# Gated-linear-attention chunk loop rebuilt with one PSUM tile per head parity, a block-diagonal recurrent state and a new split of PSUM banks

A Trainium2 kernel in Tile, reviewed for correctness before it was run.

## The reference

~~~python
import math
import jax, jax.numpy as jnp
from jax import lax
import numpy as np
D_MODEL = 1024
BATCH = 1
SEQ = 2048
DEPTH = 1
GLA_WIDTH = D_MODEL // 2
DIFF_WIDTH = D_MODEL - GLA_WIDTH
GLA_HEADS = 4
GLA_DV = GLA_WIDTH // GLA_HEADS
GLA_DK = GLA_DV // 2
GLA_QK = GLA_HEADS * GLA_DK
GLA_GATE_RANK = 16
GLA_GATE_NORM = 16.0
GLA_CHUNK = 64
DIFF_HEADS = 4
DIFF_DV = DIFF_WIDTH // DIFF_HEADS
DIFF_DQK = DIFF_DV // 2
DIFF_QK = DIFF_HEADS * 2 * DIFF_DQK
Q_BLOCK = 128
ROPE_THETA = 10000.0
D_FF = 4 * D_MODEL
EPS = 1e-6
N_ADA = 6
PROJ_SIZES = (GLA_QK, GLA_QK, GLA_WIDTH, GLA_GATE_RANK, GLA_WIDTH, DIFF_QK, DIFF_QK, DIFF_WIDTH)
PROJ_WIDTH = sum(PROJ_SIZES)
kernel_name = "hybrid_gla_diffattn_parallel_block"
def rms_norm(t, g):
    tf = t.astype(jnp.float32)
    y = tf * lax.rsqrt(jnp.mean(tf * tf, axis=-1, keepdims=True) + EPS)
    return (y * g.astype(jnp.float32)).astype(t.dtype)
def rope_tables(positions, dim):
    inv_freq = 1.0 / (ROPE_THETA ** (jnp.arange(0, dim, 2, dtype=jnp.float32) / dim))
    ang = positions.astype(jnp.float32)[..., None] * inv_freq
    return jnp.cos(ang), jnp.sin(ang)
def apply_rope(t, cos, sin):
    half = t.shape[-1] // 2
    t1 = t[..., :half].astype(jnp.float32)
    t2 = t[..., half:].astype(jnp.float32)
    return jnp.concatenate([t1 * cos - t2 * sin, t2 * cos + t1 * sin], axis=-1).astype(t.dtype)
def to_heads(t, n_heads):
    b, s, _ = t.shape
    return t.reshape(b, s, n_heads, -1).transpose(0, 2, 1, 3)
def from_heads(t):
    b, h, s, d = t.shape
    return t.transpose(0, 2, 1, 3).reshape(b, s, h * d)
def gla_chunked(q, k, v, g_log):
    bsz, nh, seq, dk = q.shape
    dv = v.shape[-1]
    n_chunks = seq // GLA_CHUNK
    def chunked(t):
        return t.astype(jnp.float32).reshape(bsz, nh, n_chunks, GLA_CHUNK, t.shape[-1]).transpose(2, 0, 1, 3, 4)
    causal = jnp.tril(jnp.ones((GLA_CHUNK, GLA_CHUNK), dtype=bool))[:, :, None]
    def step(state, inp):
        qc, kc, vc, gc = inp
        b = jnp.cumsum(gc, axis=-2)
        o_inter = jnp.einsum('bhcd,bhde->bhce', qc * jnp.exp(b), state)
        rel = b[:, :, :, None, :] - b[:, :, None, :, :]
        decay = jnp.exp(jnp.where(causal, rel, -jnp.inf))
        scores = jnp.einsum('bhid,bhjd,bhijd->bhij', qc, kc, decay)
        o_intra = jnp.einsum('bhij,bhje->bhie', scores, vc)
        b_last = b[:, :, -1:, :]
        new_state = jnp.exp(b_last[:, :, 0, :])[..., None] * state + \
            jnp.einsum('bhcd,bhce->bhde', kc * jnp.exp(b_last - b), vc)
        return new_state, o_inter + o_intra
    state0 = jnp.zeros((bsz, nh, dk, dv), jnp.float32)
    _, o = lax.scan(step, state0, (chunked(q), chunked(k), chunked(v), chunked(g_log)))
    return o.transpose(1, 2, 0, 3, 4).reshape(bsz, nh, seq, dv).astype(v.dtype)
def diff_attention(q, k, v, lam):
    seq = q.shape[3]
    scale = DIFF_DQK ** -0.5
    vf = v.astype(jnp.float32)
    outs = []
    for blk in range(seq // Q_BLOCK):
        q0, q1 = blk * Q_BLOCK, (blk + 1) * Q_BLOCK
        qb = q[:, :, :, q0:q1]
        kb = k[:, :, :, :q1]
        s = jnp.einsum('bhmqd,bhmkd->bhmqk', qb, kb).astype(jnp.float32) * scale
        mask = (q0 + jnp.arange(Q_BLOCK))[:, None] >= jnp.arange(q1)[None, :]
        p = jax.nn.softmax(jnp.where(mask, s, -jnp.inf), axis=-1)
        p_diff = p[:, :, 0] - lam * p[:, :, 1]
        outs.append(jnp.einsum('bhqk,bhkd->bhqd', p_diff, vf[:, :, :q1]))
    return jnp.concatenate(outs, axis=2).astype(v.dtype)
def hybrid_mixer(h, cos5, sin5, w_in, gate_w, gate_b, gla_norm, lq1, lk1, lq2, lk2,
                 diff_norm, w_out, lambda_init):
    bsz, seq, _ = h.shape
    proj = h @ w_in
    offsets = np.cumsum(PROJ_SIZES)[:-1].tolist()
    g_q, g_k, g_v, g_lr, g_og, d_q, d_k, d_v = jnp.split(proj, offsets, axis=-1)
    gq = to_heads(g_q, GLA_HEADS) * (GLA_DK ** -0.5)
    gk = to_heads(g_k, GLA_HEADS)
    gv = to_heads(g_v, GLA_HEADS)
    g_log = jax.nn.log_sigmoid((g_lr @ gate_w + gate_b).astype(jnp.float32)) / GLA_GATE_NORM
    g_log = to_heads(g_log, GLA_HEADS)
    go = gla_chunked(gq, gk, gv, g_log)
    go = from_heads(rms_norm(go, gla_norm)) * jax.nn.silu(g_og)
    def qk_heads(t):
        return t.reshape(bsz, seq, DIFF_HEADS, 2, DIFF_DQK).transpose(0, 2, 3, 1, 4)
    dq = apply_rope(qk_heads(d_q), cos5, sin5)
    dk = apply_rope(qk_heads(d_k), cos5, sin5)
    dv = to_heads(d_v, DIFF_HEADS)
    lam = jnp.exp(jnp.sum(lq1.astype(jnp.float32) * lk1.astype(jnp.float32))) \
        - jnp.exp(jnp.sum(lq2.astype(jnp.float32) * lk2.astype(jnp.float32))) + lambda_init
    do = diff_attention(dq, dk, dv, lam)
    do = from_heads(rms_norm(do, diff_norm) * (1.0 - lambda_init))
    return jnp.concatenate([go, do], axis=-1) @ w_out
def setup_inputs(seed: int = 0) -> dict:
    key = jax.random.key(seed)
    ks = jax.random.split(key, 24)
    f32 = jnp.float32
    def nrm(k, shape, scale):
        return jax.random.normal(k, shape, f32) * scale
    def gain(k, shape):
        return 1.0 + 0.02 * jax.random.normal(k, shape, f32)
    offsets = jax.random.randint(ks[2], (BATCH, 1), 0, 1024, dtype=jnp.int32)
    positions = offsets + jnp.arange(SEQ, dtype=jnp.int32)[None, :]
    return {
        "x": nrm(ks[0], (BATCH, SEQ, D_MODEL), 1.0),
        "c": nrm(ks[1], (BATCH, D_MODEL), 1.0),
        "positions": positions,
        "ada_w": nrm(ks[3], (DEPTH, D_MODEL, N_ADA * D_MODEL), D_MODEL ** -0.5),
        "ada_b": nrm(ks[4], (DEPTH, N_ADA * D_MODEL), 0.02),
        "pre_norm_mix": gain(ks[5], (DEPTH, D_MODEL)),
        "post_norm_mix": gain(ks[6], (DEPTH, D_MODEL)),
        "w_in": nrm(ks[7], (DEPTH, D_MODEL, PROJ_WIDTH), D_MODEL ** -0.5),
        "gla_gate_w": nrm(ks[8], (DEPTH, GLA_GATE_RANK, GLA_QK), GLA_GATE_RANK ** -0.5),
        "gla_gate_b": nrm(ks[9], (DEPTH, GLA_QK), 0.1),
        "gla_norm": gain(ks[10], (DEPTH, GLA_DV)),
        "lambda_q1": nrm(ks[11], (DEPTH, DIFF_DQK), 0.1),
        "lambda_k1": nrm(ks[12], (DEPTH, DIFF_DQK), 0.1),
        "lambda_q2": nrm(ks[13], (DEPTH, DIFF_DQK), 0.1),
        "lambda_k2": nrm(ks[14], (DEPTH, DIFF_DQK), 0.1),
        "diff_norm": gain(ks[15], (DEPTH, DIFF_DV)),
        "w_out": nrm(ks[16], (DEPTH, D_MODEL, D_MODEL), D_MODEL ** -0.5),
        "pre_norm_mlp": gain(ks[17], (DEPTH, D_MODEL)),
        "post_norm_mlp": gain(ks[18], (DEPTH, D_MODEL)),
        "w_up": nrm(ks[19], (DEPTH, D_MODEL, D_FF), D_MODEL ** -0.5),
        "w_down": nrm(ks[20], (DEPTH, D_FF, D_MODEL), D_FF ** -0.5),
    }
def reference(x, c, positions, ada_w, ada_b, pre_norm_mix, post_norm_mix, w_in, gla_gate_w,
              gla_gate_b, gla_norm, lambda_q1, lambda_k1, lambda_q2, lambda_k2, diff_norm,
              w_out, pre_norm_mlp, post_norm_mlp, w_up, w_down):
    cos, sin = rope_tables(positions, DIFF_DQK)
    cos5, sin5 = cos[:, None, None], sin[:, None, None]
    c_act = jax.nn.silu(c)
    for l in range(DEPTH):
        lambda_init = 0.8 - 0.6 * math.exp(-0.3 * l)
        ada = c_act @ ada_w[l] + ada_b[l]
        sh_a, sc_a, gt_a, sh_m, sc_m, gt_m = [a[:, None, :] for a in jnp.split(ada, N_ADA, axis=-1)]
        h = rms_norm(x, pre_norm_mix[l]) * (1.0 + sc_a) + sh_a
        y = hybrid_mixer(h, cos5, sin5, w_in[l], gla_gate_w[l], gla_gate_b[l], gla_norm[l],
                         lambda_q1[l], lambda_k1[l], lambda_q2[l], lambda_k2[l], diff_norm[l],
                         w_out[l], lambda_init)
        x = x + gt_a * rms_norm(y, post_norm_mix[l])
        h = rms_norm(x, pre_norm_mlp[l]) * (1.0 + sc_m) + sh_m
        y = jnp.square(jax.nn.relu(h @ w_up[l])) @ w_down[l]
        x = x + gt_m * rms_norm(y, post_norm_mlp[l])
    return x
_drawn_inputs = setup_inputs
def setup_inputs(seed=0):
    import zlib
    import numpy as np
    out = dict(_drawn_inputs(seed))
    spreads = {}
    factors = {'pre_norm_mix': 3.6,
     'post_norm_mix': 4.775,
     'gla_norm': 6.727,
     'lambda_k1': 4.77,
     'lambda_q2': 5.39,
     'lambda_k2': 7.916,
     'diff_norm': 8.0,
     'pre_norm_mlp': 5.91,
     'post_norm_mlp': 6.343}
    for name, (base, spread) in spreads.items():
        noise = np.random.default_rng([zlib.crc32(name.encode()), seed]).standard_normal(out[name].shape)
        drawn = base * np.exp(spread * noise) if base else spread * noise
        out[name] = __import__('jax').numpy.asarray(drawn.astype(out[name].dtype))
    for name, factor in factors.items():
        out[name] = (out[name] * factor).astype(out[name].dtype)
    return out
~~~

## The kernel before

This version failed with a data race:

~~~text
PsumBankConflict: PSUM bank conflict (core 0): PE WRITE(sps_1552) and the earlier PE WRITE(sps_1552) both use PSUM bank 5, partitions 0-31, and nothing orders them: the earlier instruction is PE instruction #887 and engine PE is only synchronized with PE instructions through #812. PSUM collision: two Tensor Engine matmuls from different row tiles (stationary operands at SBUF partitions 0 and 64, tiling mode 64x128) write the same PSUM bank quadrant (partitions 0-127 and 0-127) without ordering. The PE array runs different row tiles of one tiling mode concurrently; on trn2 this is NRT error 1004 (PSUM_COLLISION) at 4 or more fp32 columns per matmul and silently wrong sums at 1-2 columns. Order the two with a semaphore wait, or put them on different banks. (neuron-cc's scheduler fences such pairs, in a pass concourse does not run; Tile serializes the accesses to each PSUM bank.)
Prior Instruction I-1553 :  PE Matmult out=[dt.float32@sps_1552_set:[[512, 128], [1, 128]]] in=[dt.float32@qd_518_set:[[512, 64], [1, 128]], dt.float32@kd_519_set:[[512, 64], [1, 128]]] start_tensor_calc=True stop_tensor_calc=True tile_size=(64, 128) tile_position=(0, 0) 
Current Instruction I-1554 :  PE Matmult out=[dt.float32@sps_1552_set+128:[[512, 128], [1, 128]]] in=[dt.float32@qd_518_set+32768:[[512, 64], [1, 128]], dt.float32@kd_519_set+32768:[[512, 64], [1, 128]]] start_tensor_calc=True stop_tensor_calc=True tile_size=(64, 128) tile_position=(64, 0) 
~~~

Parts that the change does not touch are left out, as marked.

~~~python
import math
from contextlib import ExitStack
import concourse.bass as bass
import concourse.tile as tile
from concourse import mybir
from concourse.masks import make_identity
from concourse._compat import with_exitstack
F32 = mybir.dt.float32
F32R = mybir.dt.float32r
BF16 = mybir.dt.bfloat16
I32 = mybir.dt.int32
AF = mybir.ActivationFunctionType
ALU = mybir.AluOpType
AX = mybir.AxisListType
PSUM = bass.MemoryType.PSUM
DRAM = bass.MemoryType.DRAM
P = 128
S = 2048
D = 1024
NK = D // P
NH = 4
DFF = 4096
EPS = 1e-6
NT = S // 512
NTOK = S // P
LAM_INIT = 0.8 - 0.6 * math.exp(-0.3 * 0)
GNORM = 16.0
NEG = -3.0e38
# ... lines 29 to 31 left out
MAGIC = 12582912.0
PI_LO = 3.1415925
@with_exitstack
def tile_hybrid_block(
    ctx, tc, x, c, pos, inv_freq, ada_w, ada_b, ada_g, pre_mix, post_mix, w_in, w_lr,
    gate_w, gate_b, gla_norm, lams, diff_norm, w_out, pre_mlp, post_mlp, w_up, w_down, out,
):
    nc = tc.nc
    dram = ctx.enter_context(tc.tile_pool(name="dram", bufs=1, space=DRAM))
    const = ctx.enter_context(tc.tile_pool(name="const", bufs=1))
    kS = [dram.tile([2, P, S], F32, name=f"kS{h}") for h in range(NH)]
    qS = [dram.tile([2, P, S], F32, name=f"qS{h}") for h in range(NH)]
    vS = [dram.tile([P, NTOK, 2, P], F32, name=f"vS{h}") for h in range(NH)]
    gvS = [dram.tile([P, 512], F32, name=f"gvS{i}") for i in range(NTOK)]
    sogS = [dram.tile([P, NH, P], F32, name=f"sogS{i}") for i in range(NTOK)]
    mixS = [dram.tile([P, 2 * NH, 2, P], F32, name=f"mixS{i}") for i in range(NTOK)]
    gtS = [dram.tile([1, D], F32, name=f"gtS{i}") for i in range(2)]
    x1S = [dram.tile([P, D], F32, name=f"x1S{i}") for i in range(NTOK)]
    ident = const.tile([P, P], F32, name="ident")
    make_identity(nc, ident)
    ones = const.tile([P, P], F32, name="ones")
    nc.vector.memset(ones, 1.0)
    tri = const.tile([P, P], F32, name="tri")
    nc.gpsimd.memset(tri, 1.0)
    nc.gpsimd.affine_select(out=tri, in_=tri, pattern=[[1, P]], compare_op=ALU.is_ge, fill=0.0,
                            base=0, channel_multiplier=-1)
    cst = const.tile([P, 4], F32, name="cst")
# ... lines 59 to 63 left out
    cols = const.tile([P, 48], F32, name="cols")
    nc.sync.dma_start(cols, ada_b)
    ccol = const.tile([P, NK], F32, name="ccol")
    nc.sync.dma_start(ccol, c)
    prem = const.tile([P, 2, NK], F32, name="prem")
    nc.sync.dma_start(prem[:, 0, :], pre_mix)
    nc.sync.dma_start(prem[:, 1, :], pre_mlp)
    gnc = const.tile([P, 2], F32, name="gnc")
    nc.sync.dma_start(gnc[:, 0:1], gla_norm)
    nc.sync.dma_start(gnc[:, 1:2], diff_norm)
    gbc = const.tile([P, 2], F32, name="gbc")
    nc.sync.dma_start(gbc, gate_b)
    ivf = const.tile([P, 1], F32, name="ivf")
    nc.sync.dma_start(ivf, inv_freq)
    gw2 = const.tile([32, 2, P], F32, name="gw2")
    nc.sync.dma_start(gw2[0:16], gate_w)
    nc.sync.dma_start(gw2[16:32], gate_w)
    lamt = const.tile([P, 4, 64], F32, name="lamt")
    nc.sync.dma_start(lamt, lams.partition_broadcast(P))
    ca = const.tile([P, NK], F32, name="ca")
    nc.scalar.activation(ca, ccol, AF.Silu)
    lam_p = const.tile([P, 2, 64], F32, name="lam_p")
    nc.vector.tensor_tensor(lam_p[:, 0, :], lamt[:, 0, :], lamt[:, 1, :], op=ALU.mult)
    nc.vector.tensor_tensor(lam_p[:, 1, :], lamt[:, 2, :], lamt[:, 3, :], op=ALU.mult)
    lam_s = const.tile([P, 2], F32, name="lam_s")
    nc.vector.tensor_reduce(lam_s, lam_p, axis=AX.X, op=ALU.add)
    lam_e = const.tile([P, 2], F32, name="lam_e")
    nc.scalar.activation(lam_e, lam_s, AF.Exp)
    neglam = const.tile([P, 1], F32, name="neglam")
    nc.vector.tensor_tensor(neglam, lam_e[:, 1:2], lam_e[:, 0:1], op=ALU.subtract)
    nc.vector.tensor_scalar(neglam, neglam, -LAM_INIT, None, op0=ALU.add)
    nc.vector.tensor_scalar(gnc[:, 1:2], gnc[:, 1:2], 1.0 - LAM_INIT, None, op0=ALU.mult)
    def rsqrt_col(pool, ss, n, inv_n, tag):
        v = pool.tile([P, n], F32, tag=tag + "v", name=tag + "v")
        nc.vector.tensor_scalar(v, ss, inv_n, EPS, op0=ALU.mult, op1=ALU.add)
        y = pool.tile([P, n], F32, tag=tag + "y", name=tag + "y")
        nc.scalar.activation(y, v, AF.Ln)
        nc.scalar.activation(y, y, AF.Exp, scale=-0.5)
        w = pool.tile([P, n], F32, tag=tag + "w", name=tag + "w")
        nc.vector.tensor_tensor(w, y, y, op=ALU.mult)
        nc.vector.tensor_tensor(w, w, v, op=ALU.mult)
        nc.vector.tensor_scalar(w, w, -0.5, 1.5, op0=ALU.mult, op1=ALU.add)
        r = pool.tile([P, n], F32, tag=tag + "r", name=tag + "r")
        nc.vector.tensor_tensor(r, y, w, op=ALU.mult)
        return r
    def norm_block(pool, ps_pool, ps_tag, src, a1, sh, hi, lo, hcol, hfb, xtag, xbufs):
        xts = []
        ss = pool.tile([P, 4], F32, tag="nss", name="nss")
        for i in range(4):
            xt = pool.tile([P, D], F32, tag=xtag, name="nx", bufs=xbufs)
            nc.sync.dma_start(xt, src[i])
            junk = pool.tile([P, D], BF16, tag="njunk", name="njunk", bufs=1)
            nc.scalar.activation(junk, xt, AF.Square, accum_out=ss[:, i:i + 1])
            xts.append(xt)
        r = rsqrt_col(pool, ss, 4, 1.0 / D, "nr")
        for i in range(4):
            nc.vector.tensor_scalar(xts[i], xts[i], r[:, i:i + 1], None, op0=ALU.mult)
        for k in range(NK):
            ps = ps_pool.tile([P, 512], F32, tag=ps_tag, name="ntr")
            for i in range(4):
                nc.tensor.transpose(ps[:, i * P:(i + 1) * P], xts[i][:, k * P:(k + 1) * P], ident)
            hs = hi[:, k, hcol:hcol + 512]
            nc.scalar.activation(hs, ps, AF.Identity, bias=sh[:, k:k + 1], scale=a1[:, k:k + 1])
            hf = pool.tile([P, 512], F32, tag="tA", name="nhf", bufs=hfb)
            nc.vector.tensor_scalar(hf, ps, a1[:, k:k + 1], sh[:, k:k + 1], op0=ALU.mult, op1=ALU.add)
            nc.vector.tensor_tensor(lo[:, k, hcol:hcol + 512], hf, hs.bitcast(F32), op=ALU.subtract)
    with ExitStack() as c0:
        sb = c0.enter_context(tc.tile_pool(name="p0", bufs=2))
        pp = c0.enter_context(tc.tile_pool(name="p0ps", bufs=1, space=PSUM))
        def ps_proj(name):
            return pp.tile([P, 512], F32, tag="pp", name=name, bufs=3)
        def ada_chunk(j):
            acc = sb.tile([P, D], F32, tag="nx", name="adacc", bufs=4)
            for k in range(NK):
                raw = sb.tile([P, D], F32, tag="wraw", name="adaraw", bufs=3)
                nc.sync.dma_start(raw, ada_w[k * P:(k + 1) * P, j * D:(j + 1) * D])
                if k == 0:
                    nc.vector.tensor_scalar(acc, raw, ca[:, 0:1], None, op0=ALU.mult)
                else:
                    nc.vector.scalar_tensor_tensor(acc, raw, ca[:, k:k + 1], acc, op0=ALU.mult, op1=ALU.add)
            return acc
        def ada_cols(j):
            acc = ada_chunk(j)
            ps = ps_proj("adaps")
            for b in range(NK):
                nc.tensor.matmul(ps[:, b:b + 1], acc[:, b * P:(b + 1) * P], ones[:, 0:1], start=True, stop=True)
            nc.vector.tensor_tensor(cols[:, j * NK:(j + 1) * NK], cols[:, j * NK:(j + 1) * NK], ps[:, 0:NK],
                                    op=ALU.add)
        def ada_rows(j, g, post):
            acc = ada_chunk(j)
            rowb = sb.tile([P, D], F32, tag="nx", name="rowb", bufs=4)
            gt = sb.tile([P, D], F32, tag="nx", name="gt", bufs=4)
            nc.sync.dma_start(rowb, ada_g[g:g + 1, :].partition_broadcast(P))
            for b in range(2):
                ps = ps_proj("adaps")
                nc.tensor.matmul(ps, ones, acc[:, b * 512:(b + 1) * 512], start=True, stop=True)
                nc.vector.tensor_tensor(gt[:, b * 512:(b + 1) * 512], ps, rowb[:, b * 512:(b + 1) * 512],
                                        op=ALU.add)
            rowb2 = sb.tile([P, D], F32, tag="nx", name="rowb2", bufs=4)
            nc.sync.dma_start(rowb2, post.partition_broadcast(P))
            nc.vector.tensor_tensor(gt, gt, rowb2, op=ALU.mult)
            nc.sync.dma_start(gtS[g], gt[0:1, :])
        def make_a1(i, j):
            nc.vector.scalar_tensor_tensor(prem[:, i, :], cols[:, j * NK:(j + 1) * NK], 1.0, prem[:, i, :],
                                           op0=ALU.add, op1=ALU.mult)
        ada_cols(1)
        ada_cols(0)
        make_a1(0, 1)
        lraw = sb.tile([P, NK, 16], F32, tag="lraw", name="lraw", bufs=1)
        nc.sync.dma_start(lraw, w_lr)
        lw1 = sb.tile([P, NK, 32], F32R, tag="lw1", name="lw1", bufs=1)
        lw2 = sb.tile([P, NK, 32], F32R, tag="lw2", name="lw2", bufs=1)
# ... lines 176 to 179 left out
        rst = sb.tile([P, 512], F32, tag="rst", name="rst", bufs=1)
        nc.vector.memset(rst, 1.0)
        nc.vector.memset(rst.rearrange("p (c n) -> p c n", n=P)[:, :, 0:1], 0.0)
        state = sb.tile([P, 2, P], F32, tag="state", name="state", bufs=3)
        nc.vector.memset(state, 0.0)
        for half in range(2):
            ts2 = (2 * half, 2 * half + 1)
            hT = {}
            for t in ts2:
                hi = sb.tile([P, NK, 512], F32R, tag="hThi", name="hThi", bufs=2)
                lo = sb.tile([P, NK, 512], F32R, tag="hTlo", name="hTlo", bufs=2)
                norm_block(sb, pp, "ntr", [x[t * 512 + i * P:t * 512 + (i + 1) * P, :] for i in range(4)],
                           prem[:, 0, :], cols[:, 0:NK], hi, lo, 0, 8, "nx", 4)
                hT[t] = (hi, lo)
            def load_w(p):
                whi, wlo = [], []
                for hf in range(2):
                    raw = sb.tile([P, 4, 256], F32, tag="wraw", name="wraw", bufs=3)
                    nc.sync.dma_start(raw, w_in[p, :, 4 * hf:4 * hf + 4, :])
                    wh = sb.tile([P, 4, 256], F32R, tag="whi", name="whi", bufs=3)
                    wl = sb.tile([P, 4, 256], F32R, tag="wlo", name="wlo", bufs=3)
# ... lines 201 to 204 left out
                return whi, wlo
            def proj_t(w, cb, t):
                ps = ps_proj("projt")
                whi, wlo = w
                hi, lo = hT[t]
                cs = slice(cb * P, (cb + 1) * P)
                for k in range(NK):
                    nc.tensor.matmul(ps, whi[k][:, cs], hi[:, k, :], start=(k == 0), stop=False)
                    nc.tensor.matmul(ps, whi[k][:, cs], lo[:, k, :], start=False, stop=False)
                    nc.tensor.matmul(ps, wlo[k][:, cs], hi[:, k, :], start=False, stop=(k == NK - 1))
                return ps
            def proj_n(w, t, i2):
                ps = ps_proj("projn")
                whi, wlo = w
                hi, lo = hT[t]
                for i in range(2):
                    o = ps[:, i * 256:(i + 1) * 256]
                    tk = slice((2 * i2 + i) * P, (2 * i2 + i + 1) * P)
                    for k in range(NK):
                        nc.tensor.matmul(o, hi[:, k, tk], whi[k], start=(k == 0), stop=False)
                        nc.tensor.matmul(o, hi[:, k, tk], wlo[k], start=False, stop=False)
                        nc.tensor.matmul(o, lo[:, k, tk], whi[k], start=False, stop=(k == NK - 1))
                return ps
            E, Ei, ebt = {}, {}, {}
            for t in ts2:
                hi, lo = hT[t]
                ps = ps_proj("lrps")
                for k in range(NK):
                    nc.tensor.matmul(ps[0:32, :], lw1[:, k, :], hi[:, k, :], start=(k == 0), stop=False)
                    nc.tensor.matmul(ps[0:32, :], lw2[:, k, :], lo[:, k, :], start=False, stop=(k == NK - 1))
                lrT = sb.tile([32, 512], F32, tag="lrT", name="lrT", bufs=1)
                nc.vector.tensor_copy(lrT, ps[0:32, :])
                eb = sb.tile([P, 2, 4], F32, tag="eb", name="eb", bufs=4)
                ebt[t] = eb
                for j in range(2):
                    zp = ps_proj("zps")
                    nc.tensor.matmul(zp, gw2[:, j, :], lrT, start=True, stop=True)
                    za = sb.tile([P, 512], F32, tag="tA", name="za", bufs=8)
                    nc.scalar.activation(za, zp, AF.Abs, bias=gbc[:, j:j + 1])
                    zm = sb.tile([P, 512], F32, tag="tA", name="zm", bufs=8)
                    nc.vector.tensor_scalar(zm, zp, gbc[:, j:j + 1], 0.0, op0=ALU.add, op1=ALU.min)
                    nc.scalar.activation(za, za, AF.Exp, scale=-1.0)
                    nc.scalar.activation(za, za, AF.Ln, bias=one_c)
                    nc.vector.tensor_tensor(zm, zm, za, op=ALU.subtract)
                    b16 = sb.tile([P, 512], F32, tag="tA", name="b16", bufs=8)
                    nc.vector.tensor_tensor_scan(b16, rst, zm, 0.0, op0=ALU.mult, op1=ALU.add)
                    e1 = sb.tile([P, 512], F32, tag="qd", name="qd", bufs=4)
                    e2 = sb.tile([P, 512], F32, tag="kd", name="kd", bufs=4)
                    nc.scalar.activation(e1, b16, AF.Exp, scale=1.0 / GNORM)
                    nc.scalar.activation(e2, b16, AF.Exp, scale=-1.0 / GNORM)
                    nc.vector.tensor_copy(eb[:, j, :], e1.rearrange("p (c n) -> p c n", n=P)[:, :, P - 1])
                    E[t, j], Ei[t, j] = e1, e2
            w = load_w(0)
            for j in range(2):
# ... lines 259 to 262 left out
            for j in range(2):
                for t in ts2:
                    ps = proj_t(w, j, t)
                    nc.vector.tensor_tensor(Ei[t, j], ps, Ei[t, j], op=ALU.mult)
            for q in range(2):
                w = load_w(2 + q)
                for t in ts2:
                    for i2 in range(2):
                        ps = proj_n(w, t, i2)
                        ev = sb.tile([P, 2, 256], F32, tag="tA", name="gvev", bufs=8)
# ... lines 273 to 275 left out
            for q in range(2):
                w = load_w(4 + q)
                for j in range(2):
                    for t in ts2:
                        ps = proj_t(w, j, t)
                        ev = sb.tile([P, 512], F32, tag="tA", name="ogev", bufs=8)
# ... lines 282 to 284 left out
            for t in ts2:
                for ci in range(4):
                    ck = 4 * t + ci
                    cs = slice(ci * P, (ci + 1) * P)
                    gv = sb.tile([P, 512], F32, tag="gv", name="gv", bufs=2)
                    nc.sync.dma_start(gv, gvS[ck])
                    sog = sb.tile([P, NH, P], F32, tag="sog", name="sog", bufs=2)
                    nc.sync.dma_start(sog, sogS[ck])
                    tps = pp.tile([P, 256], F32, tag="gm", name="tps", bufs=1)
                    for j in range(2):
                        nc.tensor.transpose(tps[:, j * P:(j + 1) * P], Ei[t, j][:, cs], ident)
                    kdT = sb.tile([P, 256], F32, tag="kdT", name="kdT", bufs=2)
                    nc.scalar.copy(kdT, tps)
                    sps = pp.tile([P, NH, P], F32, tag="gs", name="sps", bufs=1)
                    for h in range(NH):
                        r = slice(64 * (h % 2), 64 * (h % 2) + 64)
                        nc.tensor.matmul(sps[:, h, :], Ei[t, h // 2][r, cs], E[t, h // 2][r, cs],
                                         start=True, stop=True)
                    AT = sb.tile([P, NH, P], F32, tag="AT", name="AT", bufs=2)
                    nc.vector.tensor_tensor(AT, sps, tri.unsqueeze(1).broadcast_to([P, NH, P]), op=ALU.mult)
                    ops = pp.tile([P, NH, P], F32, tag="go", name="ops", bufs=1)
                    for h in range(NH):
                        r = slice(64 * (h % 2), 64 * (h % 2) + 64)
                        nc.tensor.matmul(ops[:, h, :], E[t, h // 2][r, cs], state[r, h // 2, :],
                                         start=True, stop=False)
                        nc.tensor.matmul(ops[:, h, :], AT[:, h, :], gv[:, h * P:(h + 1) * P],
                                         start=False, stop=True)
                    ups = pp.tile([P, 2, P], F32, tag="gm", name="ups", bufs=1)
                    for h in range(NH):
                        r = slice(64 * (h % 2), 64 * (h % 2) + 64)
                        nc.tensor.matmul(ups[r, h // 2, :], kdT[:, h * 64:(h + 1) * 64], gv[:, h * P:(h + 1) * P],
                                         start=True, stop=True)
                    ns = sb.tile([P, 2, P], F32, tag="state", name="state", bufs=3)
                    nc.vector.tensor_tensor(ns, state, ups, op=ALU.add)
                    for j in range(2):
                        nc.vector.tensor_scalar(ns[:, j, :], ns[:, j, :], ebt[t][:, j, ci:ci + 1], None,
                                                op0=ALU.mult)
                    state = ns
                    ss = sb.tile([P, NH], F32, tag="gss", name="gss", bufs=2)
                    for h in range(NH):
                        junk = sb.tile([P, P], BF16, tag="gjunk", name="gjunk", bufs=1)
                        nc.scalar.activation(junk, ops[:, h, :], AF.Square, accum_out=ss[:, h:h + 1])
                    rr = rsqrt_col(sb, ss, NH, 1.0 / P, "gr")
                    on = sb.tile([P, NH, P], F32, tag="on", name="on", bufs=1)
                    nc.vector.tensor_tensor(on, ops, rr.unsqueeze(2).broadcast_to([P, NH, P]), op=ALU.mult)
                    gps = pp.tile([P, NH, P], F32, tag="gt", name="gps", bufs=1)
                    for h in range(NH):
                        nc.tensor.transpose(gps[:, h, :], on[:, h, :], ident)
                    mf = sb.tile([P, NH, P], F32, tag="mf", name="mf", bufs=1)
                    nc.vector.scalar_tensor_tensor(mf, gps, gnc[:, 0:1], sog, op0=ALU.mult, op1=ALU.mult)
                    mo = sb.tile([P, NH, 2, P], F32R, tag="mo", name="mo", bufs=1)
                    nc.vector.tensor_copy(mo[:, :, 0, :], mf)
                    nc.vector.tensor_tensor(mo[:, :, 1, :], mf, mo[:, :, 0, :].bitcast(F32), op=ALU.subtract)
                    nc.sync.dma_start(mixS[ck][:, 0:NH, :, :], mo.bitcast(F32))
            cosT, sinT = {}, {}
            for t in ts2:
                pi = sb.tile([P, 512], I32, tag="tA", name="posi", bufs=8)
                nc.sync.dma_start(pi, pos[:, t * 512:(t + 1) * 512].partition_broadcast(P))
                ang = sb.tile([P, 512], F32, tag="tA", name="ang", bufs=8)
                nc.vector.tensor_copy(ang, pi)
                nc.vector.tensor_scalar(ang, ang, ivf, None, op0=ALU.mult)
                nn = sb.tile([P, 512], F32, tag="tA", name="nn", bufs=8)
                nc.vector.tensor_scalar(nn, ang, 1.0 / (2 * math.pi), MAGIC, op0=ALU.mult, op1=ALU.add)
                nc.vector.tensor_scalar(nn, nn, -MAGIC, None, op0=ALU.add)
                for cc in (TWO_PI_1, TWO_PI_2, TWO_PI_3):
                    nc.vector.scalar_tensor_tensor(ang, nn, -cc, ang, op0=ALU.mult, op1=ALU.add)
                nc.vector.tensor_scalar(ang, ang, PI_LO, -PI_LO, op0=ALU.min, op1=ALU.max)
                sn = sb.tile([P, 512], F32, tag="sinT", name="sinT", bufs=2)
                nc.scalar.activation(sn, ang, AF.Sin)
                cn = sb.tile([P, 512], F32, tag="cosT", name="cosT", bufs=2)
# ... lines 355 to 357 left out
            for p in range(4):
# ... lines 359 to 361 left out
                for t in ts2:
                    fab = []
                    for cb in range(2):
                        ps = proj_t(w, cb, t)
                        f = sb.tile([P, 512], F32, tag="tA", name="rf", bufs=8)
                        nc.scalar.activation(f, ps, AF.Copy, scale=scale)
                        fab.append(f)
                    fa, fb = fab
                    r1 = sb.tile([P, 512], F32, tag="tA", name="r1", bufs=8)
                    r2 = sb.tile([P, 512], F32, tag="tA", name="r2", bufs=8)
                    r3 = sb.tile([P, 512], F32, tag="tA", name="r3", bufs=8)
# ... lines 373 to 376 left out
                    nc.vector.tensor_tensor(fa, fa, sinT[t], op=ALU.mult)
                    nc.vector.tensor_tensor(fb, fa, r3, op=ALU.add)
                    for g, src in ((0, r1), (1, fb)):
                        hi = sb.tile([P, 512], F32R, tag="rhi", name="rhi", bufs=2)
                        lo = sb.tile([P, 512], F32R, tag="rlo", name="rlo", bufs=2)
                        nc.vector.tensor_copy(hi, src)
                        nc.vector.tensor_tensor(lo, src, hi.bitcast(F32), op=ALU.subtract)
                        for cm in range(4):
                            hd, m = 2 * (p % 2) + cm // 2, cm % 2
                            rows = slice(32 * cm, 32 * cm + 32)
                            tk = slice(t * 512, (t + 1) * 512)
                            nc.sync.dma_start(dst[hd][m, 32 * g:32 * g + 32, tk], hi[rows].bitcast(F32))
                            nc.sync.dma_start(dst[hd][m, 64 + 32 * g:96 + 32 * g, tk], lo[rows].bitcast(F32))
            for q in range(2):
                w = load_w(10 + q)
                for t in ts2:
                    for i2 in range(2):
                        ps = proj_n(w, t, i2)
                        hi = sb.tile([P, 2, 256], F32R, tag="rhi", name="vhi", bufs=2)
                        lo = sb.tile([P, 2, 256], F32R, tag="rlo", name="vlo", bufs=2)
                        psv = ps.rearrange("p (a b) -> p a b", a=2)
                        nc.scalar.copy(hi, psv)
                        nc.vector.tensor_tensor(lo, psv, hi.bitcast(F32), op=ALU.subtract)
                        for hh in range(2):
                            b0 = 4 * t + 2 * i2
# ... lines 402 to 410 left out
    with ExitStack() as c1:
        sb = c1.enter_context(tc.tile_pool(name="p1", bufs=2))
        pp = c1.enter_context(tc.tile_pool(name="p1ps", bufs=1, space=PSUM))
        gtg = sb.tile([P, D], F32, tag="gtg", name="gtg", bufs=1)
        nc.sync.dma_start(gtg, gtS[0].partition_broadcast(P))
        dmask = sb.tile([P, 512], F32, tag="dmask", name="dmask", bufs=1)
# ... lines 417 to 419 left out
        wohi = sb.tile([P, NK, D], F32R, tag="wohi", name="wohi", bufs=1)
        wolo = sb.tile([P, NK, D], F32R, tag="wolo", name="wolo", bufs=1)
        for k in range(NK):
            raw = sb.tile([P, D], F32, tag="wx", name="woraw", bufs=3)
# ... lines 424 to 426 left out
        def softmax_tile(h, t, j, Kc, qt):
# ... lines 428 to 430 left out
            sums = sb.tile([P, 2], F32, tag="sums", name="sums", bufs=4)
            for m in range(2):
                pt = sb.tile([P, S], F32, tag="P", name="P", bufs=5)
                nm = sb.tile([P, 4], F32, tag="nm", name="nm", bufs=4)
                for cidx in range(t + 1):
                    wd = 512 if cidx < t else P * (j + 1)
                    ps = pp.tile([P, 512], F32, tag="S", name="S", bufs=3)
# ... lines 438 to 453 left out
            rs = sb.tile([P, 2], F32, tag="rs", name="rs", bufs=4)
# ... lines 455 to 460 left out
        for t in range(NT):
            for h in range(NH):
                Kc, Vc = [], []
                for cidx in range(t + 1):
                    kt = sb.tile([P, 2, 512], F32R, tag="K", name="K", bufs=5)
# ... lines 466 to 468 left out
                    vt = sb.tile([P, 4, 2, P], F32R, tag="V", name="V", bufs=4)
                    nc.sync.dma_start(vt.bitcast(F32), vS[h][:, 4 * cidx:4 * cidx + 4, :, :])
                    Vc.append(vt)
                for u in range(2):
                    q0 = 512 * t + 256 * u
                    qt = sb.tile([P, 2, 2, 256], F32R, tag="q", name="q", bufs=2)
# ... lines 475 to 481 left out
                    ops = pp.tile([P, 512], F32, tag="O", name="O", bufs=1)
                    for kb2 in range(nb // 2):
                        tp = pp.tile([P, 2, 256], F32, tag="PT", name="PT", bufs=2)
                        diag = kb2 == nb // 2 - 1
                        hi = sb.tile([P, 2, 256], F32R, tag="PThi", name="PThi", bufs=2)
                        lo = sb.tile([P, 2, 256], F32R, tag="PTlo", name="PTlo", bufs=2)
# ... lines 488 to 502 left out
                        for b in range(2):
                            kb = 2 * kb2 + b
                            sl = slice(P, 256) if diag and b == 1 else slice(0, 256)
                            vt = Vc[kb // 4]
                            vh, vl = vt[:, kb % 4, 0, :], vt[:, kb % 4, 1, :]
                            last = diag and b == 1
                            nc.tensor.matmul(ops[:, sl], vh, hi[:, b, sl], start=(kb == 0), stop=False)
                            nc.tensor.matmul(ops[:, sl], vh, lo[:, b, sl], start=False, stop=False)
                            nc.tensor.matmul(ops[:, sl], vl, hi[:, b, sl], start=False, stop=last)
                    o = ops[:, 0:256]
                    sq = sb.tile([P, 256], F32, tag="sq", name="sq", bufs=1)
                    nc.scalar.activation(sq, o, AF.Square)
                    sps = pp.tile([P, 512], F32, tag="S", name="rs", bufs=3)
                    nc.tensor.matmul(sps[:, 0:256], ones, sq, start=True, stop=True)
                    v = sb.tile([P, 256], F32, tag="rv", name="rv", bufs=1)
                    nc.vector.tensor_scalar(v, sps[:, 0:256], 1.0 / P, EPS, op0=ALU.mult, op1=ALU.add)
                    y = sb.tile([P, 256], F32, tag="ry", name="ry", bufs=1)
                    nc.scalar.activation(y, v, AF.Ln)
                    nc.scalar.activation(y, y, AF.Exp, scale=-0.5)
                    nc.gpsimd.tensor_tensor(v, v, y, op=ALU.mult)
                    nc.gpsimd.tensor_tensor(v, v, y, op=ALU.mult)
                    nc.vector.tensor_scalar(v, v, -0.5, 1.5, op0=ALU.mult, op1=ALU.add)
                    nc.gpsimd.tensor_tensor(y, y, v, op=ALU.mult)
                    mf = sb.tile([P, 256], F32, tag="dmf", name="dmf", bufs=1)
                    nc.vector.scalar_tensor_tensor(mf, o, gnc[:, 1:2], y, op0=ALU.mult, op1=ALU.mult)
                    mo = sb.tile([P, 2, 2, P], F32R, tag="dmo", name="dmo", bufs=2)
# ... lines 529 to 531 left out
                    for i in range(2):
                        nc.sync.dma_start(mixS[4 * t + 2 * u + i][:, NH + h, :, :], mo[:, i, :, :].bitcast(F32))
            for i in range(4):
                tk = 4 * t + i
                mx = sb.tile([P, 2 * NH, 2, P], F32R, tag="mx", name="mx", bufs=2)
                nc.sync.dma_start(mx.bitcast(F32), mixS[tk])
                yps = []
                ss = sb.tile([P, 2], F32, tag="wss", name="wss", bufs=2)
                for b in range(2):
                    yp = pp.tile([P, 512], F32, tag="Y", name="Y", bufs=2)
                    cs = slice(512 * b, 512 * b + 512)
                    for k in range(NK):
                        nc.tensor.matmul(yp, mx[:, k, 0, :], wohi[:, k, cs], start=(k == 0), stop=False)
                        nc.tensor.matmul(yp, mx[:, k, 0, :], wolo[:, k, cs], start=False, stop=False)
                        nc.tensor.matmul(yp, mx[:, k, 1, :], wohi[:, k, cs], start=False, stop=(k == NK - 1))
                    junk = sb.tile([P, 512], BF16, tag="wjunk", name="wjunk", bufs=1)
                    nc.scalar.activation(junk, yp, AF.Square, accum_out=ss[:, b:b + 1])
                    yps.append(yp)
                s1 = sb.tile([P, 1], F32, tag="ws1", name="ws1", bufs=2)
                nc.vector.tensor_tensor(s1, ss[:, 0:1], ss[:, 1:2], op=ALU.add)
                r = rsqrt_col(sb, s1, 1, 1.0 / D, "wr")
                xt = sb.tile([P, D], F32, tag="wx", name="wxt", bufs=3)
                nc.sync.dma_start(xt, x[tk * P:(tk + 1) * P, :])
                yt = sb.tile([P, D], F32, tag="wx", name="wyt", bufs=3)
                for b in range(2):
                    cs = slice(512 * b, 512 * b + 512)
                    nc.vector.scalar_tensor_tensor(yt[:, cs], yps[b], r, gtg[:, cs], op0=ALU.mult, op1=ALU.mult)
                nc.gpsimd.tensor_tensor(xt, xt, yt, op=ALU.add)
                nc.sync.dma_start(x1S[tk], xt)
    with ExitStack() as c2:
        sb = c2.enter_context(tc.tile_pool(name="p2", bufs=2))
        pp = c2.enter_context(tc.tile_pool(name="p2ps", bufs=1, space=PSUM))
        FC = 2
        gtg = sb.tile([P, D], F32, tag="gtg", name="gtg", bufs=1)
        nc.sync.dma_start(gtg, gtS[1].partition_broadcast(P))
        for half in range(2):
            hi = sb.tile([P, NK, 1024], F32R, tag="h2hi", name="h2hi", bufs=1)
            lo = sb.tile([P, NK, 1024], F32R, tag="h2lo", name="h2lo", bufs=1)
            for t in range(2):
                tk0 = 8 * half + 4 * t
                norm_block(sb, pp, "ntr", [x1S[tk0 + i] for i in range(4)], prem[:, 1, :], cols[:, 24:32],
                           hi, lo, 512 * t, 2, "mraw", 5)
            yacc = sb.tile([P, 8, D], F32, tag="yacc", name="yacc", bufs=1)
            for fc in range(32 // FC):
                us, wds = [], []
                for f in range(FC):
                    ff = fc * FC + f
                    raw = sb.tile([P, NK, P], F32, tag="mraw", name="upraw", bufs=5)
                    nc.sync.dma_start(raw, w_up[ff])
                    whi = sb.tile([P, NK, P], F32R, tag="uphi", name="uphi", bufs=2)
                    wlo = sb.tile([P, NK, P], F32R, tag="uplo", name="uplo", bufs=2)
                    nc.scalar.copy(whi, raw)
                    nc.vector.tensor_tensor(wlo, raw, whi.bitcast(F32), op=ALU.subtract)
                    raw = sb.tile([P, D], F32, tag="mraw", name="dnraw", bufs=5)
                    nc.sync.dma_start(raw, w_down[ff * P:(ff + 1) * P, :])
                    dhi = sb.tile([P, D], F32R, tag="dnhi", name="dnhi", bufs=4)
                    dlo = sb.tile([P, D], F32R, tag="dnlo", name="dnlo", bufs=4)
                    nc.scalar.copy(dhi, raw)
                    nc.vector.tensor_tensor(dlo, raw, dhi.bitcast(F32), op=ALU.subtract)
                    wds.append((dhi, dlo))
                    ut = []
                    for t in range(2):
                        ps = pp.tile([P, 512], F32, tag="up", name="up", bufs=3)
                        tk = slice(512 * t, 512 * t + 512)
                        for k in range(NK):
                            nc.tensor.matmul(ps, whi[:, k, :], hi[:, k, tk], start=(k == 0), stop=False)
                            nc.tensor.matmul(ps, whi[:, k, :], lo[:, k, tk], start=False, stop=False)
                            nc.tensor.matmul(ps, wlo[:, k, :], hi[:, k, tk], start=False, stop=(k == NK - 1))
                        r = sb.tile([P, 512], F32, tag="relu", name="relu", bufs=2)
                        nc.scalar.activation(r, ps, AF.Relu)
                        nc.vector.tensor_tensor(r, r, r, op=ALU.mult)
                        uhi = sb.tile([P, 512], F32R, tag="uhi", name="uhi", bufs=6)
                        ulo = sb.tile([P, 512], F32R, tag="ulo", name="ulo", bufs=6)
                        nc.scalar.copy(uhi, r)
                        nc.vector.tensor_tensor(ulo, r, uhi.bitcast(F32), op=ALU.subtract)
                        ut.append((uhi, ulo))
                    us.append(ut)
                for i in range(8):
                    tk = slice((i % 4) * P, (i % 4) * P + P)
                    for b in range(2):
                        cs = slice(512 * b, 512 * b + 512)
                        ps = pp.tile([P, 512], F32, tag="dn", name="dn", bufs=4)
                        for f in range(FC):
                            uhi, ulo = us[f][i // 4]
                            dhi, dlo = wds[f]
                            nc.tensor.matmul(ps, uhi[:, tk], dhi[:, cs], start=(f == 0), stop=False)
                            nc.tensor.matmul(ps, uhi[:, tk], dlo[:, cs], start=False, stop=False)
                            nc.tensor.matmul(ps, ulo[:, tk], dhi[:, cs], start=False, stop=(f == FC - 1))
                        if fc == 0:
                            nc.scalar.copy(yacc[:, i, cs], ps)
                        else:
                            nc.vector.tensor_tensor(yacc[:, i, cs], yacc[:, i, cs], ps, op=ALU.add)
            for i in range(8):
                tk = 8 * half + i
                ss = sb.tile([P, 1], F32, tag="fss", name="fss", bufs=2)
                junk = sb.tile([P, D], BF16, tag="njunk", name="fjunk", bufs=1)
                nc.scalar.activation(junk, yacc[:, i, :], AF.Square, accum_out=ss)
                r = rsqrt_col(sb, ss, 1, 1.0 / D, "fr")
                xt = sb.tile([P, D], F32, tag="mraw", name="fx", bufs=5)
                nc.sync.dma_start(xt, x1S[tk])
                nc.vector.scalar_tensor_tensor(yacc[:, i, :], yacc[:, i, :], r, gtg, op0=ALU.mult,
                                               op1=ALU.mult)
                nc.vector.tensor_tensor(xt, xt, yacc[:, i, :], op=ALU.add)
                nc.sync.dma_start(out[tk * P:(tk + 1) * P, :], xt)
_INV_FREQ = [
# ... lines 637 to 644 left out
def _layout(inputs):
# ... lines 646 to 652 left out
    r["inv_freq"] = np.tile(np.array(_INV_FREQ, np.float32), 4)[:, None]
# ... lines 654 to 659 left out
    gq, gk, gv, lr, og, dq, dk, dv = np.split(w, [256, 512, 1024, 1040, 1552, 2064, 2576], axis=1)
    def rot(a):
        return a.reshape(D, 2, 4, 2, 32).transpose(0, 1, 3, 2, 4).reshape(D, 512)
    wc = np.concatenate([gq, gk, gv, og, rot(dq), rot(dk), dv], axis=1)
# ... lines 664 to 676 left out
_INS = ["x", "c", "pos", "inv_freq", "ada_w", "ada_b", "ada_g", "pre_mix", "post_mix", "w_in", "w_lr", "gate_w",
        "gate_b", "gla_norm", "lams", "diff_norm", "w_out", "pre_mlp", "post_mlp", "w_up", "w_down"]
_OUTS = [((2048, 1024), "float32")]
def kernel(**inputs):
# ... lines 681 to 688 left out
    for name in _INS:
        a = laid[name]
        arrays[f"in_{name}_dram"] = a
        args.append(nc.dram_tensor(f"in_{name}_dram", a.shape, _mybir.dt.from_np(a.dtype), kind="ExternalInput").ap())
    for i, (shape, dtype) in enumerate(_OUTS):
        dt = _mybir.dt.from_np(_np.dtype(dtype))
        args.append(nc.dram_tensor(f"out_{i}_dram", shape, dt, kind="ExternalOutput").ap())
# ... lines 696 to 701 left out
~~~

## The change

The GLA chunk loop used to put score matmuls contracting over partitions 0-63 and over 64-127 into one PSUM bank. The new version gives each head parity its own score tile. It keeps the recurrent state as a zero-padded block-diagonal tensor, so the inter-chunk product contracts over all 128 partitions, and it forms the state update with one full-width matmul per head pair. The norm transposes, key transpose, state update and output transpose now share a two-slot tag, which keeps the phase within eight banks.

~~~diff
--- before.py
+++ after.py
@@ -105,9 +105,9 @@
         nc.vector.tensor_scalar(w, w, -0.5, 1.5, op0=ALU.mult, op1=ALU.add)
         r = pool.tile([P, n], F32, tag=tag + "r", name=tag + "r")
         nc.vector.tensor_tensor(r, y, w, op=ALU.mult)
         return r
-    def norm_block(pool, ps_pool, ps_tag, src, a1, sh, hi, lo, hcol, hfb, xtag, xbufs):
+    def norm_block(pool, ps_pool, ps_tag, src, a1, sh, hi, lo, hcol, hfb, xtag, xbufs, psb):
         xts = []
         ss = pool.tile([P, 4], F32, tag="nss", name="nss")
         for i in range(4):
             xt = pool.tile([P, D], F32, tag=xtag, name="nx", bufs=xbufs)
@@ -118,9 +118,9 @@
         r = rsqrt_col(pool, ss, 4, 1.0 / D, "nr")
         for i in range(4):
             nc.vector.tensor_scalar(xts[i], xts[i], r[:, i:i + 1], None, op0=ALU.mult)
         for k in range(NK):
-            ps = ps_pool.tile([P, 512], F32, tag=ps_tag, name="ntr")
+            ps = ps_pool.tile([P, 512], F32, tag=ps_tag, name="ntr", bufs=psb)
             for i in range(4):
                 nc.tensor.transpose(ps[:, i * P:(i + 1) * P], xts[i][:, k * P:(k + 1) * P], ident)
             hs = hi[:, k, hcol:hcol + 512]
             nc.scalar.activation(hs, ps, AF.Identity, bias=sh[:, k:k + 1], scale=a1[:, k:k + 1])
@@ -179,18 +179,21 @@
         nc.vector.tensor_tensor(lw1[:, :, 16:32], lraw, lw1[:, :, 0:16].bitcast(F32), op=ALU.subtract)
         rst = sb.tile([P, 512], F32, tag="rst", name="rst", bufs=1)
         nc.vector.memset(rst, 1.0)
         nc.vector.memset(rst.rearrange("p (c n) -> p c n", n=P)[:, :, 0:1], 0.0)
-        state = sb.tile([P, 2, P], F32, tag="state", name="state", bufs=3)
-        nc.vector.memset(state, 0.0)
+        states = []
+        for i in range(2):
+            st = sb.tile([P, 2, 2, P], F32, tag=f"state{i}", name=f"state{i}", bufs=1)
+            nc.vector.memset(st, 0.0)
+            states.append(st)
         for half in range(2):
             ts2 = (2 * half, 2 * half + 1)
             hT = {}
             for t in ts2:
                 hi = sb.tile([P, NK, 512], F32R, tag="hThi", name="hThi", bufs=2)
                 lo = sb.tile([P, NK, 512], F32R, tag="hTlo", name="hTlo", bufs=2)
-                norm_block(sb, pp, "ntr", [x[t * 512 + i * P:t * 512 + (i + 1) * P, :] for i in range(4)],
-                           prem[:, 0, :], cols[:, 0:NK], hi, lo, 0, 8, "nx", 4)
+                norm_block(sb, pp, "gx", [x[t * 512 + i * P:t * 512 + (i + 1) * P, :] for i in range(4)],
+                           prem[:, 0, :], cols[:, 0:NK], hi, lo, 0, 8, "nx", 4, 2)
                 hT[t] = (hi, lo)
             def load_w(p):
                 whi, wlo = [], []
                 for hf in range(2):
@@ -289,46 +292,47 @@
                     gv = sb.tile([P, 512], F32, tag="gv", name="gv", bufs=2)
                     nc.sync.dma_start(gv, gvS[ck])
                     sog = sb.tile([P, NH, P], F32, tag="sog", name="sog", bufs=2)
                     nc.sync.dma_start(sog, sogS[ck])
-                    tps = pp.tile([P, 256], F32, tag="gm", name="tps", bufs=1)
+                    tps = pp.tile([P, 256], F32, tag="gx", name="tps", bufs=2)
                     for j in range(2):
                         nc.tensor.transpose(tps[:, j * P:(j + 1) * P], Ei[t, j][:, cs], ident)
                     kdT = sb.tile([P, 256], F32, tag="kdT", name="kdT", bufs=2)
                     nc.scalar.copy(kdT, tps)
-                    sps = pp.tile([P, NH, P], F32, tag="gs", name="sps", bufs=1)
-                    for h in range(NH):
-                        r = slice(64 * (h % 2), 64 * (h % 2) + 64)
-                        nc.tensor.matmul(sps[:, h, :], Ei[t, h // 2][r, cs], E[t, h // 2][r, cs],
+                    AT = sb.tile([P, 2, 2, P], F32, tag="AT", name="AT", bufs=2)
+                    for hh in range(2):
+                        sps = pp.tile([P, 2, P], F32, tag="gs", name="sps", bufs=2)
+                        r = slice(64 * hh, 64 * hh + 64)
+                        for j in range(2):
+                            nc.tensor.matmul(sps[:, j, :], Ei[t, j][r, cs], E[t, j][r, cs], start=True, stop=True)
+                        nc.vector.tensor_tensor(AT[:, :, hh, :], sps, tri.unsqueeze(1).broadcast_to([P, 2, P]),
+                                                op=ALU.mult)
+                    state, ns = states[ck % 2], states[(ck + 1) % 2]
+                    ops = pp.tile([P, NH, P], F32, tag="go", name="ops", bufs=1)
+                    for j in range(2):
+                        for hh in range(2):
+                            nc.tensor.matmul(ops[:, 2 * j + hh, :], E[t, j][:, cs], state[:, j, hh, :],
+                                             start=True, stop=False)
+                            nc.tensor.matmul(ops[:, 2 * j + hh, :], AT[:, j, hh, :],
+                                             gv[:, (2 * j + hh) * P:(2 * j + hh + 1) * P], start=False, stop=True)
+                    ups = pp.tile([P, 2, 2, P], F32, tag="gx", name="ups", bufs=2)
+                    for j in range(2):
+                        nc.tensor.matmul(ups[:, j, :, :], kdT[:, j * P:(j + 1) * P], gv[:, 256 * j:256 * j + 256],
                                          start=True, stop=True)
-                    AT = sb.tile([P, NH, P], F32, tag="AT", name="AT", bufs=2)
-                    nc.vector.tensor_tensor(AT, sps, tri.unsqueeze(1).broadcast_to([P, NH, P]), op=ALU.mult)
-                    ops = pp.tile([P, NH, P], F32, tag="go", name="ops", bufs=1)
-                    for h in range(NH):
-                        r = slice(64 * (h % 2), 64 * (h % 2) + 64)
-                        nc.tensor.matmul(ops[:, h, :], E[t, h // 2][r, cs], state[r, h // 2, :],
-                                         start=True, stop=False)
-                        nc.tensor.matmul(ops[:, h, :], AT[:, h, :], gv[:, h * P:(h + 1) * P],
-                                         start=False, stop=True)
-                    ups = pp.tile([P, 2, P], F32, tag="gm", name="ups", bufs=1)
-                    for h in range(NH):
-                        r = slice(64 * (h % 2), 64 * (h % 2) + 64)
-                        nc.tensor.matmul(ups[r, h // 2, :], kdT[:, h * 64:(h + 1) * 64], gv[:, h * P:(h + 1) * P],
-                                         start=True, stop=True)
-                    ns = sb.tile([P, 2, P], F32, tag="state", name="state", bufs=3)
-                    nc.vector.tensor_tensor(ns, state, ups, op=ALU.add)
+                    for hh in range(2):
+                        r = slice(64 * hh, 64 * hh + 64)
+                        nc.vector.tensor_tensor(ns[r, :, hh, :], state[r, :, hh, :], ups[r, :, hh, :], op=ALU.add)
                     for j in range(2):
-                        nc.vector.tensor_scalar(ns[:, j, :], ns[:, j, :], ebt[t][:, j, ci:ci + 1], None,
+                        nc.vector.tensor_scalar(ns[:, j, :, :], ns[:, j, :, :], ebt[t][:, j, ci:ci + 1], None,
                                                 op0=ALU.mult)
-                    state = ns
                     ss = sb.tile([P, NH], F32, tag="gss", name="gss", bufs=2)
                     for h in range(NH):
                         junk = sb.tile([P, P], BF16, tag="gjunk", name="gjunk", bufs=1)
                         nc.scalar.activation(junk, ops[:, h, :], AF.Square, accum_out=ss[:, h:h + 1])
                     rr = rsqrt_col(sb, ss, NH, 1.0 / P, "gr")
                     on = sb.tile([P, NH, P], F32, tag="on", name="on", bufs=1)
                     nc.vector.tensor_tensor(on, ops, rr.unsqueeze(2).broadcast_to([P, NH, P]), op=ALU.mult)
-                    gps = pp.tile([P, NH, P], F32, tag="gt", name="gps", bufs=1)
+                    gps = pp.tile([P, NH, P], F32, tag="gx", name="gps", bufs=2)
                     for h in range(NH):
                         nc.tensor.transpose(gps[:, h, :], on[:, h, :], ident)
                     mf = sb.tile([P, NH, P], F32, tag="mf", name="mf", bufs=1)
                     nc.vector.scalar_tensor_tensor(mf, gps, gnc[:, 0:1], sog, op0=ALU.mult, op1=ALU.mult)
@@ -569,9 +573,9 @@
             lo = sb.tile([P, NK, 1024], F32R, tag="h2lo", name="h2lo", bufs=1)
             for t in range(2):
                 tk0 = 8 * half + 4 * t
                 norm_block(sb, pp, "ntr", [x1S[tk0 + i] for i in range(4)], prem[:, 1, :], cols[:, 24:32],
-                           hi, lo, 512 * t, 2, "mraw", 5)
+                           hi, lo, 512 * t, 2, "mraw", 5, 1)
             yacc = sb.tile([P, 8, D], F32, tag="yacc", name="yacc", bufs=1)
             for fc in range(32 // FC):
                 us, wds = [], []
                 for f in range(FC):
~~~

## The check

The check is the build for the chip, then a run in the instruction-level simulator with its race detector on. The run must end, and the outputs must be finite and agree with the reference within bounds. The ways it can end:

A. it passes
B. a data race: two accesses to the same memory (SBUF, PSUM or DRAM) that nothing orders, a PSUM bank conflict among them
C. a semaphore race: a wait that different increments can meet, or an increment or clear that is not ordered with a wait and can change what the wait sees
D. deadlock or hang: instructions wait on each other for ever, whether the build finds the cycle, the simulator stops, or the run times out
E. NaN or inf turns up in an output or on the way
F. wrong values: finite, but they differ from the reference by more than the check allows
G. a read of memory that was never written or still holds another tile's data, or an access out of bounds
H. the build refuses the kernel: no space, an operand or instruction that the hardware rules do not allow, or a check of the builder such as low-precision accumulation
I. the chip stops the program with an error

## The review, before the run

**PE row tiles against PSUM banks.** The reported race was `sps` at row tiles 0 and 64 in one bank. `sps` is now allocated inside `for hh in range(2)`, and both of its matmuls use the same `r`, so a bank sees one row tile per allocation.

When a "gs" slot is reused, the new PE write waits for the DVE multiply into `AT[:, :, hh, :]`. That multiply itself waited for the second PE write. Even if parity 0 later lands in parity 1's old bank, the two are ordered through DVE.

The old `ops` and `ups` loops held the same kind of hazard, or sliced partitions.
- `ops` now uses `E[t, j][:, cs]` and `state[:, j, hh, :]`, K=128.
- `AT`/`gv` is K=128.
- `ups[:, j, :, :]` is K=128 with 128 output partitions.

The `zp` matmul (K=32) only ever sits at row 0. The visible matmuls of the later phases are all K=128. The S matmul of `softmax_tile` is hidden, but the [hi; lo] stacking of `kS` and `qS` over 128 partitions points to K=128.

**Bank count.** Phase 0 uses pp 3 + gx 2 + gs 2 + go 1 = 8. Phase 2 uses ntr 1 (`psb`=1) + up 3 + dn 4 = 8. Every "gx" tile is at most 2 KiB per partition.

**Slot order.** "gx" goes tps, ups, gps, then the next tps. When `gps` is first written, the reader of `tps` (`nc.scalar.copy(kdT, tps)`) is earlier in the code. When the next `tps` comes, the `ns` adds have read `ups`. When the next `ups` comes, `mf` has read `gps`. No release depends on a later tile of its tag, so no cycle forms.

**Accumulation bits.** The four `ops` groups run start, then stop, one after another in one bank. A later `start=True` clears bits, not data, and no group is open then. The Trainium skill's PSUM page allows this. The two `ups` matmuls are single-shot.

**State.** `states[ck % 2]` and `states[(ck + 1) % 2]` alternate over ck = 0..15, across both halves. Chunk 0 reads the zeroed `states[0]`.

Both tiles are fully memset, so the off-diagonal blocks are written. Only `ns[r, :, hh, :]` gets the add, and the decay multiply leaves 0 × eb = 0. Overwriting a state that PE read a chunk earlier is a tracked WAR on a live tile.

**Indices.** Head h = 2j + hh throughout.
- `kdT[:, j*P:(j+1)*P]` holds heads 2j and 2j+1 at 64 columns each.
- `gv[:, 256*j:256*j+256]` holds their values.
- The diagonal block of `ups` is rows 64·hh, column block hh, which is exactly what the add reads.
- The `AT` layout [j, hh] matches its readers.
- The partition-64 add starts at 64 in all three operands and has one PSUM input.

**Space.** The state grows from 3 KiB to 4 KiB per partition. The visible phase-0 tags sum to about 204,300 bytes, plus about 4,600 of constants, against about 212,800 usable. Roughly 4 KiB stays free unless hidden lines add a tag.

**Numerics.** The decay algebra is unchanged: (state + Σ kd·v)·exp(b_last). With gate spread near 4, a 128-token sum divided by 16 is roughly −20 to −30, so exp(−b) is about 1e13. This is finite, so neither the masked product nor the cross-head zero product becomes NaN.

**Least trusted.** `nc.tensor.matmul(ups[:, j, :, :], ...)` has a 3-D output [128, 2, 128] beside a 2-D moving operand of 256 columns. The element counts agree and the output is contiguous, but a strict shape check would refuse it. After that come the phases behind the old failure point, especially the hidden softmax and its precision, because the previous run stopped before reaching them.

Chances: A 72%, B 7%, C 1%, D 3%, E 2%, F 8%, G 2%, H 4%, I 1%.

Forecast: A

## The result

The version passed the check.

## Why

**Score banks.** The earlier run decides what was wrong: I-1553 at `tile_position=(0, 0)` and I-1554 at `tile_position=(64, 0)` both wrote `sps_1552`. The tool said PE was "only synchronized with PE instructions through #812", while the earlier write was #887. Issue order on PE did not count as ordering between row tiles.

The new code takes `sps` inside `for hh in range(2)`, with `r = slice(64 * hh, 64 * hh + 64)` fixed for both matmuls. One tile therefore holds one row tile. Across reuse of a "gs" slot, the reader `nc.vector.tensor_tensor(AT[:, :, hh, :], sps, ...)` stands between the old PE writes and the new ones, and it waits for the old ones. One `sps` tile for both parities, with all four matmuls written before its reader, would have restored the reported pair.

**Inter-chunk product.** The old loop wrote `ops` from `state[r, h // 2, :]` with 64 rows and from `AT[:, h, :]` with 128 rows. The new one uses `E[t, j][:, cs]` against `state[:, j, hh, :]`, so every write into `ops` contracts over 128 rows. Whether the old `ops` loop would also have been reported is not run, since that run stopped at `sps`.

**Zero blocks of the state.** A full-height contraction is right only if rows of the other head meet zeros. Both state tiles are allocated once with `bufs=1` and cleared by `nc.vector.memset(st, 0.0)`. The add touches only `ns[r, :, hh, :]`, and the decay multiply keeps zero at zero.

A fresh rotating `ns` tile per chunk, as before, would have broken this. Its off-diagonal blocks would never have been written, and `nc.vector.tensor_scalar(ns[:, j, :, :], ...)` would have read them (not run).

**State alternation.** `ck = 4 * t + ci` runs 0 to 15 over both halves. Chunk 7 writes `states[0]` and chunk 8 reads `states[0]`. Overwriting a tile that the previous chunk's PE and DVE read is a dependency Tile tracks on that tile.

**State update.** `ups[:, j, :, :]` holds all four head products of a pair. The add reads only rows 64·hh with column block hh, the matching head, so the cross-head blocks are dropped. Reading `ups` whole would have filled the zero blocks and mixed heads.

**Banks and slots.** Before, phase 0 took pp 3, ntr 1, gm 1, gs 1, go 1, gt 1, which is 8. Now it takes pp 3, gx 2, gs 2, go 1, again 8. Doubling "gs" without merging ntr, gm and gt would have made 9.

The "gx" order per chunk is `tps`, `ups`, `gps`. Each slot's previous readers (the `kdT` copy, the `ns` adds, `mf`) come earlier in the code than the write that needs the slot, so no cycle forms. In phase 2, `psb` is 1: 1 + 3 + 4 = 8.

**Not settled.** Only the whole change was run. The earlier run shows that the `sps` pair had to be separated or ordered; no run shows which other parts were necessary. The pass does not show the numerical margin. The row tiling of hidden matmuls, such as those in `softmax_tile`, is not printed; the pass shows that the detector reported no such pair there.

## On a chip

No chip run is shown. The Trainium skill's PSUM page says two TensorE writes from different row tiles of one tiling mode into one bank and quadrant raise error 1004 or give silently wrong sums; the visible code no longer has such an unordered pair in `sps` or `ops`, but only a run would confirm it for the hidden lines. How close the chip's Exp and Ln tables come to the simulated ones, and so whether the error bound still holds, is also open; nothing shown settles it.

## The review in hindsight

The forecast was right. The deciding step was to follow "gs" past a single allocation: "Even if parity 0 later lands in parity 1's old bank, the two are ordered through DVE." That closed slot reuse as a way for the reported race to come back. The walk through `ups` and the zero blocks then lowered the wrong-value risk, and the bank sums closed the PSUM space risk.

The place named as least trusted, the 3-D output `ups[:, j, :, :]` beside a 256-column moving operand, was accepted by the build.

One sentence was loose: "The old `ops` and `ups` loops held the same kind of hazard, or sliced partitions." The two cases differ. Old `ups` contracted over all 128 partitions of `kdT` and `gv` and sliced only its output partitions, which makes column tiles. The PSUM page allows column tiles to share a bank. Of the two, only `ops` mixed row positions in one bank, and no run tested it. This did not affect the forecast.

The range given for the decay exponent was an estimate, not a derivation. The finite, agreeing result supports the conclusion but not that figure.

## What to carry to other kernels

When matmuls slice the contraction partitions, list the row tile of every write into each PSUM bank. PE issue order does not keep two row tiles of one tiling mode from running at the same time, so where they write one bank and quadrant, check that a wait or an explicit drain stands between their writes, for example through a reader on another engine that waits for every earlier write and that the next write waits for.

If such slices are replaced by a full-height contraction with zero padding, check that the padding is written before the first read and that every later update either skips it or maps zero to zero. Recount the banks of each phase whenever a tag gains a slot.
